# A change to a kernel

A Trainium2 kernel in raw Bass. Each change is traced through the code before it is run; then its result is given, and at the end why.

## The inputs

From the reference program:

~~~python
D_MODEL = 2048
BATCH = 1
SEQ = 256
DEPTH = 1
D_MIX = D_MODEL
HG_DK = 128
HG_DV = 128
HG_WIDTH = D_MIX // 2
HG_HEADS = HG_WIDTH // HG_DV
HG_QK = HG_HEADS * HG_DK
GDN_DK = 128
GDN_DV = 128
GDN_WIDTH = D_MIX - HG_WIDTH
GDN_HEADS = GDN_WIDTH // GDN_DV
GDN_QK = GDN_HEADS * GDN_DK
CONV_K = 4
CHUNK = 64
D_FF = 4 * D_MODEL
N_MOD = 6
EPS = 1e-6
HG_COLS = 2 * HG_QK + 2 * HG_WIDTH
GDN_CONV_CH = 2 * GDN_QK + GDN_WIDTH
GDN_COLS = GDN_CONV_CH + GDN_WIDTH + 2 * GDN_HEADS
IN_COLS = HG_COLS + GDN_COLS
HEAD_DIM = 64
Q_BLOCK = 128
RMS_EPS = 1e-6
MASK_VALUE = -1e30
ALIBI_MAX_EXP = 8.0
FOX_HEADS = 7
NSA_HEADS = 8
NSA_KV_GROUPS = 2
NSA_CMP_LEN = 32
NSA_CMP_STRIDE = 16
NSA_SEL_BLOCK = 64
NSA_TOP_N = 16
NSA_WINDOW = 512
NSA_FORCE_SCORE = 1e4
DIL_CONFIGS = ((128, 1), (512, 4), (2048, 16))
DIL_HEADS_PER_GROUP = 3
DIL_HEADS = DIL_HEADS_PER_GROUP * len(DIL_CONFIGS)
DIFF_HEADS = 4
DIFF_QK_DIM = 64
DIFF_V_DIM = 2 * DIFF_QK_DIM
NSA_KV = NSA_KV_GROUPS * HEAD_DIM
def setup_inputs(seed=0):
    out = dict(first_inputs(seed))
    for name, value in second_inputs(seed + 1).items():
        if name != "x":
            out[name + "_2"] = value
    return out
def setup_inputs(seed=0):
    import zlib
    import numpy as np
    out = dict(_drawn_inputs(seed))
    spreads = {}
    factors = {'post_mix_norm': 3.46,
     'pre_ffn_norm': 3.545,
     'post_ffn_norm': 3.823,
     'hg_norm': 4.441,
     'gdn_norm': 5.573,
     'ada_b_2': 2.953,
     'norm_mix_g_2': 8.0,
     'norm_ffn_g_2': 8.0,
     'fox_f_bias_2': 40.287,
     'nsa_cmp_pos_2': 7.829,
     'diff_lambda_2': 6.421,
     'diff_subln_g_2': 49.244,
     'final_norm_g_2': 21.22}
    for name, (base, spread) in spreads.items():
        noise = np.random.default_rng([zlib.crc32(name.encode()), seed]).standard_normal(out[name].shape)
        drawn = base * np.exp(spread * noise) if base else spread * noise
        out[name] = __import__('jax').numpy.asarray(drawn.astype(out[name].dtype))
    for name, factor in factors.items():
        out[name] = (out[name] * factor).astype(out[name].dtype)
    return out
~~~

## The kernel

This version passes the check below. Parts that the changes do not touch are left out, as marked.

~~~python
from contextlib import ExitStack
import numpy as np
import concourse.bass as bass
from concourse import mybir
ALU = mybir.AluOpType
ACT = mybir.ActivationFunctionType
AX = mybir.AxisListType
F32 = mybir.dt.float32
F32R = mybir.dt.float32r
I32 = mybir.dt.int32
P = 128
SEQ = 256
TT = SEQ // P
D = 2048
KT = D // P
# ... lines 16 to 19 left out
KG = 4
CW = 512
NT = CW // P
HH = 8
# ... lines 24 to 51 left out
class Stream:
    def __init__(self, source, unit, turns, first):
        self.source, self.unit, self.turns, self.first = source, unit, turns, first
        self.by_rows = False
        self.groups = unit * turns
def by_columns(w, chunk0=0):
    v = w.rearrange("(g k p) n -> p g k n", p=P, k=KG)
    return lambda i, q: v[:, q % 4, :, bass.ds((i * 2 + (q // 4 + chunk0)) * CW, CW)]
COLUMN_ORDER = [HF // HH, HQ // HH, GQ // HH, GK // HH, GV // HH, HI // HH, HG // HH, GG // HH]
def by_rows(w):
    v = w.rearrange("(g k p) n -> p g k n", p=P, k=KG // 2)
    return lambda i, q: v[:, q, :, 2 * CW * COLUMN_ORDER[i]:2 * CW * (COLUMN_ORDER[i] + 1)]
def refill(sp, core, stream, i, q):
    slot = q % RING
    if isinstance(i, int):
        g = stream.first + stream.unit * i + q
        slot = g % RING
        if g >= RING:
            sp.wait_ge(core.used, g - RING + 1)
    else:
        sp.wait_ge(core.used, i * stream.unit + (stream.first + q - RING + 1))
    src = stream.source(i, q)
    ring = core.rows_ring if stream.by_rows else core.ring
    sp.dma_start(ring[:, slot, 0:src.shape[1], 0:src.shape[2]], src).then_inc(core.landed[slot], 16)
def prefetch(sp, core, stream):
    for g in range(RING):
        refill(sp, core, stream, g // stream.unit, g % stream.unit)
def load_rest(sp, core, stream):
    if stream.unit % RING == 0:
        with sp.Fori(0, stream.turns - 1) as i:
            for q in range(RING, stream.unit):
                refill(sp, core, stream, i, q)
            for q in range(RING):
                refill(sp, core, stream, i + 1, q)
        for q in range(RING, stream.unit):
            refill(sp, core, stream, stream.turns - 1, q)
    else:
        for g in range(RING, stream.groups):
            refill(sp, core, stream, g // stream.unit, g % stream.unit)
# ... lines 91 to 104 left out
ASLOTS = 4
# ... lines 106 to 108 left out
ADA_BANK = 7
def ada_column(which, chunk):
    return NMOD * which + NT * chunk
def add_bias(nc, core, which, chunk, chunks, bank=ADA_BANK):
    at, n = NT * chunk, NT * chunks
    bias = (C_BADA, C_BADA2)[which] + at
    sums = ada_column(which, chunk)
    return nc.vector.tensor_tensor(core.mod[:, which, at:at + n], core.ps[:, bank, sums:sums + n],
                                   core.cols[:, bias:bias + n], ALU.add)
class Ada:
    def __init__(self, ctx, nc, core, parts, turns, slots=ASLOTS, ring=None, acc=None):
        self.slots, self.landed = slots, core.ada_landed[slots]
        self.nc, self.core, self.turns = nc, core, turns
# ... lines 122 to 129 left out
        self.ring = ring if ring is not None else sb(f"ada_weights_{self.chunks0}", [P, slots, AK, CW])
        self.acc = acc if acc is not None else sb(f"ada_sums_{self.chunks0}", [P, self.per_turn, 2, CW])
    def load(self, queue, i, q):
        w, _, chunk0, stride = self.parts[q // AGROUPS]
        queue.dma_start(self.ring[:, q % self.slots], w[:, q % AGROUPS, :, bass.ds((i * stride + chunk0) * CW, CW)]
                       ).then_inc(self.landed[q % self.slots], 16)
    def load_when_free(self, queue, i, q):
        steps = KT * self.per_turn
        queue.wait_ge(self.core.ada_steps, i * steps + (KT * self.chunks0 + AK * (q - self.slots + 1)))
        self.load(queue, i, q)
    def first_loads(self, queue):
        for q in range(self.slots):
            self.load(queue, 0, q)
    def other_loads(self, queue):
        n = self.per_turn * AGROUPS
        for load in range(self.slots, self.turns * n):
            self.load_when_free(queue, load // n, load % n)
    def multiply(self, dve, i):
        for s in range(self.per_turn * KT):
            self.step(dve, i, s)
    def step(self, dve, i, s):
        nc, core, n = self.nc, self.core, self.per_turn
        c, k = s // KT, s % KT
        which = self.parts[c][1]
        if s == 0:
            dve.wait_ge(core.ada_sums_taken, i * n + (self.chunks0 + 1))
        q = c * AGROUPS + k // AK
        if k % AK == 0:
            dve.wait_ge(self.landed[q % self.slots],
                        i * (16 * self.per_slot) + 16 * (self.landed0 + q // self.slots + 1))
        w = self.ring[:, q % self.slots, k % AK, :]
        acc = self.acc[:, c, k % 2, :]
        number = core.c_act[:, KT * which + k:KT * which + k + 1]
        if k < 2:
            ins = nc.vector.tensor_scalar(acc, w, number, None, ALU.mult)
        else:
            dve.wait_ge(core.ada_steps, i * (KT * n) + (KT * (self.chunks0 + c) + k - 1))
            ins = nc.vector.scalar_tensor_tensor(out=acc, in0=w, scalar=number, in1=acc, op0=ALU.mult,
                                                 op1=ALU.add)
        ins.then_inc(core.ada_steps, 1)
        if k == KT - 1:
            dve.wait_ge(core.ada_steps, i * (KT * n) + KT * (self.chunks0 + c + 1))
            nc.vector.tensor_tensor(self.acc[:, c, 0, :], self.acc[:, c, 0, :], self.acc[:, c, 1, :], ALU.add
                                    ).then_inc(core.ada_sums_ready, 1)
    def sum_part(self, pe, i, c, bank=ADA_BANK):
        nc, core = self.nc, self.core
        _, which, chunk0, stride = self.parts[c]
        pe.wait_ge(core.ada_sums_ready, i * self.per_turn + (self.chunks0 + c + 1))
        for j in range(NT):
            column = i * (NT * stride) + (ada_column(which, chunk0) + j)
            ins = nc.tensor.matmul(core.ps[:, bank, bass.ds(column, 1)], self.acc[:, c, 0, j * P:(j + 1) * P],
                                   core.ones[:, 0:1], start=True, stop=True, skip_group_check=True)
        ins.then_inc(core.ada_sums_taken, 1)
    def sum_partitions(self, pe, i):
        for c in range(self.per_turn):
            self.sum_part(pe, i, c)
    def add_biases(self, dve):
        dve.wait_ge(self.core.ada_sums_taken, self.chunks0 + self.turns * self.per_turn + 1)
# ... lines 188 to 194 stand in the diff
    g = stream.first + n
    kg, column = n % KG, NT * (n // KG)
    pe.wait_ge(core.landed[g % RING], 16 * (g // RING + 1))
    for k in range(KG):
        kt = KG * kg + k
        for j in range(NT):
            ins = nc.tensor.matmul(core.ps[:, PE_BANK, column + j:column + j + 1],
                                   core.ring[:, g % RING, k, j * P:(j + 1) * P], core.c_act[:, kt:kt + 1],
                                   start=(kt == 0 and j == 0), stop=(kt == KT - 1 and j == NT - 1),
                                   skip_group_check=True)
    ins.then_inc(core.used, 1)
def add_group_bias(nc, core, chunk):
    at, sums = NT * chunk, NT * PE_CHUNKS.index(chunk)
    return nc.vector.tensor_tensor(core.mod[:, 0, at:at + NT], core.ps[:, PE_BANK, sums:sums + NT],
                                   core.cols[:, C_BADA + at:C_BADA + at + NT], ALU.add)
def input_factors(nc, core, first, end):
    return nc.vector.scalar_tensor_tensor(
        out=core.aff[:, 0, first:end], in0=core.mod[:, 0, KT + first:KT + end], scalar=1.0,
        in1=core.cols[:, C_PREMIX + first:C_PREMIX + end], op0=ALU.add, op1=ALU.mult)
def scale_input(nc, core, n):
    for k in range(4 * n, 4 * n + 4):
        nc.vector.scalar_tensor_tensor(out=core.hT[:, k, :], in0=core.xT[:, k, :], scalar=core.aff[:, 0, k:k + 1],
                                       in1=core.rs[:], op0=ALU.mult, op1=ALU.mult).then_inc(core.scaled, 1)
def shift_input(nc, core, act, n):
    for k in range(4 * n, 4 * n + 4):
        act.wait_ge(core.scaled, k + 1)
        ins = nc.scalar.activation(core.hT[:, k, :], core.hT[:, k, :], ACT.Identity, bias=core.mod[:, 0, k:k + 1])
    return ins
SUMS_SETUP = 0
def phase_setup(nc, core, t, ada):
    pe_stream = core.streams["ada_first"]
# ... lines 226 to 229 left out
    with ExitStack() as ctx:
# ... lines 231 to 237 left out
        def _(sp):
            rows = lambda a, r: a.rearrange("l n -> (l n)").rearrange("(r p) -> r p", p=P)
            sp.dma_start(c_rows[0:KT], rows(t["c"], KT)).then_inc(c_in, 16)
            sp.dma_start(c_rows[KT:2 * KT], rows(t["c_2"], KT)).then_inc(c_in, 16)
            sp.dma_start(x_rows, t["x"][0].rearrange("(t p) f -> p t f", p=P)).then_inc(x_in, 16)
            for n in range(4):
                ada.load(sp, 0, n)
            prefetch(sp, core, pe_stream)
            for n in range(4, FIRST_ASLOTS):
                ada.load(sp, 0, n)
            loads, groups = len(DVE_CHUNKS) * AGROUPS, pe_stream.groups
            rest = loads - FIRST_ASLOTS - LAST_LOADS
            for g in range(RING, groups):
                refill(sp, core, pe_stream, g // pe_stream.unit, g % pe_stream.unit)
                at = g - RING
                for n in range(rest * at // (groups - RING), rest * (at + 1) // (groups - RING)):
                    ada.load_when_free(sp, 0, FIRST_ASLOTS + n)
            first_product = core.streams["in_1"]
            refill(sp, core, first_product, 0, 0)
            for n in range(loads - LAST_LOADS, loads):
                ada.load_when_free(sp, 0, n)
            refill(sp, core, first_product, 0, 1)
# ... lines 260 to 278 left out
        def _(act):
            def load(part, at, src):
                act.dma_start(vec_rows[at:at + src.shape[0], part, 0:src.shape[1]], src).then_inc(vec_in, 16)
            rows = lambda a: a.rearrange("l n -> (l n)").rearrange("(r p) -> r p", p=P)
            load(0, 0, rows(t["b_ada"]))
            for n, name in enumerate(("pre_mix_norm", "post_mix_norm", "pre_ffn_norm", "post_ffn_norm")):
                load(1, 16 * n, rows(t[name]))
            load(1, 64, t["hg_norm"])
            load(1, 65, t["gdn_norm"])
            load(1, 66, t["hg_lb_logits"].rearrange("l h d -> (l h) d"))
            load(2, 0, t["gdn_conv_w"][0].rearrange("k (c p) -> (k c) p", p=P))
            load(3, 0, rows(t["ada_b_2"]))
            load(4, 0, rows(t["norm_mix_g_2"]))
            load(4, 16, rows(t["norm_ffn_g_2"]))
            load(4, 32, t["diff_subln_g_2"])
            load(4, 33, t["final_norm_g_2"].rearrange("(r p) -> r p", p=P))
            pos = t["nsa_cmp_pos_2"][0].rearrange("a l d -> (a l) d")
            load(5, 0, pos)
# ... lines 297 to 322 left out
        def _(pe):
# ... lines 324 to 342 left out
            for g in range(pe_stream.groups):
                ada_group(nc, core, pe, g)
                if g in SUM_BEHIND_GROUP:
                    c = SUM_BEHIND_GROUP.index(g)
                    ada.sum_part(pe, 0, c, SUM_BANKS[c])
# ... lines 348 to 355 left out
        def _(dve):
            v = core.dve
            def steps(first, end):
                for n in range(first, end):
                    ada.step(dve, 0, n)
# ... lines 361 to 385 left out
            add_bias(nc, core, 0, 0, 1, SUM_BANKS[0])
            v.link(dve, add_bias(nc, core, 0, NT, 1, SUM_BANKS[1]))
# ... lines 388 to 391 left out
            add_bias(nc, core, 0, 1, 1, SUM_BANKS[2])
            v.link(dve, add_bias(nc, core, 0, NT + 1, 1, SUM_BANKS[3]))
# ... lines 394 to 417 left out
        self.nc, self.core, self.link, self.squares, self.points = nc, core, link, squares, points
# ... lines 419 to 443 left out
    def __init__(self, nc, core, link, at, square_points, sum_points, gained=None):
        self.nc, self.core, self.link, self.at, self.gained = nc, core, link, at, gained
# ... lines 446 to 478 left out
    def __init__(self, nc, core, link, gain, which, shift, scale, x_squares, y_squares=None, y=None, y_gain=None,
                 y_gate=None):
        self.nc, self.core, self.link = nc, core, link
# ... lines 482 to 512 left out
        nc, core, v = self.nc, self.core, self.core.dve
# ... lines 514 to 525 left out
        nc, core, link, hT = self.nc, self.core, self.link, self.core.hT
# ... lines 527 to 555 left out
def phase_split_product(nc, core, name, following, chunk_steps, ada=None, ada_turns=None, entry=None, leaving=None, late=None):
    st = core.streams[name]
# ... lines 558 to 560 left out
    per_chunk = st.unit // chunks
    tiles_per_turn = KG * st.unit
    wide = per_chunk > 4
    halves_of = lambda q: (q % 2, q // 2) if wide else (q // per_chunk, q % per_chunk)
    last_group = [st.unit - 2, st.unit - 1] if wide else [per_chunk - 1, 2 * per_chunk - 1]
# ... lines 566 to 570 left out
    with ExitStack() as ctx:
        with_ada = (ada_turns or st.turns) if ada else 0
        ring = None if wide else core.hT[:].rearrange("p a b -> p (a b)").rearrange(
            "p (s k n) -> p s k n", s=ASLOTS, k=AK)
        ada = Ada(ctx, nc, core, ada, with_ada, ring=ring) if ada else None
        x = ctx.enter_context(nc.sbuf_tensor(f"h_parts_{g0}", [P, depth if wide else KT, 2, SEQ], F32R))
        w = ctx.enter_context(nc.sbuf_tensor(f"weight_parts_{g0}", [P, depth, 2, CW], F32R))
# ... lines 578 to 586 left out
        def x_slot(i, kt):
            return (i * (KG * st.unit // 2) + kt) % depth if wide else kt
# ... lines 589 to 597 left out
        def empty(eng, which, i, c):
            on, step = chunk_steps[c]
            if on == which:
                for nt in range(NT):
                    tile_done(eng, i, c, nt)
                    step(eng, i, NT * c + nt, acc(c, nt)).then_inc(core.free[c], 1)
# ... lines 604 to 606 left out
        def _(sp):
            load_rest(sp, core, st)
            if following:
                prefetch(sp, core, core.streams[following])
        @block.scalar
        def _(act):
# ... lines 613 to 616 left out
            def high(i, q):
                fills = st.unit // RING
# ... lines 619 to 629 left out
            def turn(i, first=1):
                for q in range(first, st.unit):
# ... lines 632 to 680 left out
        def _(dve):
# ... lines 682 to 687 left out
            def low(i, q, with_sums):
                for k in range(0, KG, take):
# ... lines 690 to 703 left out
                    if with_sums and start <= q < st.unit - 1:
                        n, slots, at = (ada.per_turn * KT, KG * (st.unit - 1 - start) // take,
                                        (KG * (q - start) + k) // take)
                        for s in range(n * at // slots, n * (at + 1) // slots):
                            ada.step(dve, i, s)
            def turn(i, with_sums, first=1):
                for q in range(first, st.unit):
# ... lines 711 to 755 left out
        def _(pe):
            def turn(i, with_sums):
                for q in range(st.unit):
                    if leaving:
                        leaving.on_pe(pe, i, q)
                    if with_sums and q == st.unit - 1:
                        ada.sum_partitions(pe, i)
                    for k in range(KG):
# ... lines 764 to 780 left out
                        if k < KG - take:
                            pe.wait_ge(core.low_ready, i * ((KG - 1) * st.unit) + ((KG - 1) * (g0 + q) + k + 1))
                        else:
                            pe.wait_ge(core.used, i * st.unit + (st.first + q + 1))
# ... lines 785 to 830 left out
        before = self.at[name] - self.COUNT
# ... lines 832 to 838 left out
        self.banks, self.order, self.at = banks, [], {}
        self.claimed, self.released = {"act": 0, "dve": 0}, {"act": 0, "dve": 0}
        self.filled = ctx.enter_context(nc.semaphore(f"{name}_filled"))
        self.emptied = {e: ctx.enter_context(nc.semaphore(f"{name}_emptied_{e}")) for e in self.claimed}
    def claim(self, pe, name, engine):
        before = len(self.order) - len(self.banks)
        if before >= 0:
            by, n = self.order[before]
            pe.wait_ge(self.emptied[by], n)
        self.claimed[engine] += 1
        self.at[name] = len(self.order)
        self.order.append((engine, self.claimed[engine]))
        return self.bank(name)
    def release_of(self, name):
        return self.order[self.at[name]][1]
    def bank(self, name):
        return self.banks[self.at[name] % len(self.banks)]
    def wait_filled(self, eng, name):
        eng.wait_ge(self.filled, self.at[name] + 1)
        return self.bank(name)
    def releases(self, engine, name):
        self.released[engine] += 1
        assert self.order[self.at[name]] == (engine, self.released[engine])
        return self.emptied[engine]
class Pace:
    def __init__(self, programs):
        self.slot, self.programs = -1, programs
    def until(self, slot):
        while self.slot < slot:
            yield
    def at(self, slot):
# ... lines 870 to 881 stand in the diff
    TILES = KG * st.unit
    SLOTS = TILES * st.turns
    LAST = st.turns - 1
    turn_of = {group * HH: turn for turn, group in enumerate(COLUMN_ORDER)}
    flat = lambda a, n: big[:, a:a + n, :].rearrange("p a b -> p (a b)")
    q_all, k_all = flat(HQ, HH), flat(HF, HH)
    NL = len(LEVELS) + 1
    f0, x0 = list(core.claimed), core.split_phases
    level_slot = lambda l: LEVEL_SLOT + LEVEL_SLOTS * l
    fill_slot = lambda l, n: level_slot(l) + 8 + 2 * n
    value_slot = fill_slot(NL - 1, 4)
    head_slot = value_slot + 7
    mean_slot = head_slot + 8
    steps = ("sig_ready", "f_ready", "lf_ready", "k_ready", "scanned", "diff_ready", "exp_ready", "prod_ready",
             "sq_ready", "rs_ready", "silu_ready", "convolved", "conv_act", "qk_squared", "qk_rooted", "z_ready", "softplus", "gates_in",
             "last_shift")
    qk_fill_slots = [head_slot + n for n in (-3, -2, -1, 1, 3, 5, 7, 9)]
    rooted = lambda part: flat((HQ, HF)[part], HH)
    def place(k):
        return k // 2, k % 2, 2 * (k % 2) + k // 2
    with ExitStack() as ctx:
        s = {n: ctx.enter_context(nc.semaphore(n)) for n in steps}
        for_heads = Ring(ctx, nc, "hgrn_bank", (4, 5, 6))
        ring = flat(GG, HH).rearrange("p (s k n) -> p s k n", s=IN_1_ASLOTS, k=AK)
        x = ctx.enter_context(nc.sbuf_tensor("in_1_h_parts", [P, KT, 2, SEQ], F32R))
# ... lines 907 to 916 stand in the diff
        b = hT[:, HH:2 * HH, :].rearrange("p a b -> p (a b)")
        block = ctx.enter_context(nc.Block())
        def evicted(eng, columns):
            for c in range(2):
                eng.wait_ge(core.free[c], f0[c] + NT * (turn_of[columns] + 2))
        def acc(c, nt):
            return ps[:, 2 * c + nt // 2, (nt % 2) * SEQ:(nt % 2 + 1) * SEQ]
        @block.sync
        def _(sp):
            for g in range(RING, st.groups):
                i, q = g // st.unit, g % st.unit
# ... lines 928 to 934 stand in the diff
            def gates():
                yield from pace.until(GATE_SLOT)
                pe.wait_ge(s["gates_in"], 16)
                bank = for_heads.claim(pe, "gates", "act")
                for n in range(KT):
                    yield from pace.until(GATE_SLOT + n)
                    ins = nc.tensor.matmul(ps[0:2 * HH, bank, 0:SEQ], core.w_gates[:, n, :], hT[:, n, :],
                                           start=(n == 0), stop=(n == KT - 1), skip_group_check=True)
                ins.then_inc(for_heads.filled, 1)
                yield from pace.until(GATE_SLOT + KT + 8)
                pe.wait_ge(for_heads.emptied["act"], for_heads.release_of("gates"))
                bank = for_heads.claim(pe, "betas", "act")
                nc.tensor.matmul(ps[0:HH, bank, 0:SEQ], core.ident[0:2 * HH, HH:2 * HH], both_gates, start=True,
                                 stop=True, skip_group_check=True).then_inc(for_heads.filled, 1)
            def diagonal():
                for n in range(4):
                    yield from pace.until(72 + 2 * n)
                    if n == 0:
                        evicted(pe, HQ)
                        pe.wait_ge(s["k_ready"], 1)
                    bank = for_heads.claim(pe, ("diag", n), "dve")
                    for j in range(4):
                        at = n * 512 + j * P
                        ins = nc.tensor.matmul(ps[:, bank, j * P:(j + 1) * P], k_all[:, at:at + P],
                                               q_all[:, at:at + P], start=True, stop=True, skip_group_check=True)
                    ins.then_inc(for_heads.filled, 1)
            def level(l):
                for n in range(2 if l == 0 else 4):
                    yield from pace.until(fill_slot(l, n))
                    if n == 0:
                        pe.wait_ge(s["prod_ready"], l + 1)
# ... lines 966 to 987 left out
            def outputs():
                for n in range(4):
# ... lines 990 to 994 left out
                    for j in range(2):
# ... lines 996 to 998 left out
                        nc.tensor.matmul(out[:, 0:P], v0, A[:, h, 0, :], start=True, stop=True, skip_group_check=True)
                        nc.tensor.matmul(out[:, P:SEQ], v0, A[:, h, 2, :], start=True, stop=False,
                                         skip_group_check=True)
                        ins = nc.tensor.matmul(out[:, P:SEQ], v1, A[:, h, 1, :], start=False, stop=True,
# ... lines 1003 to 1012 left out
                for n in range(8):
                    yield from pace.until(qk_fill_slots[n])
                    pe.wait_ge(s["qk_squared"], n // 4 + 1)
                    bank = for_heads.claim(pe, ("ssq", n), "act")
                    nc.tensor.matmul(ps[:, bank, :], core.ones[:], rooted(n // 4)[:, 512 * (n % 4):512 * (n % 4) + 512],
                                     start=True, stop=True, skip_group_check=True).then_inc(for_heads.filled, 1)
            pace = Pace([gates(), diagonal()] + [level(l) for l in range(NL)]
                        + [values(), key_squares(), outputs(), mean_squares()])
            for slot in range(SLOTS):
                i, q, k = slot // TILES, slot % TILES // KG, slot % KG
                c, row, part = place(k)
                kt = 2 * q + row
                if i == 0 and c == 0 and kt % 4 == 0:
                    pe.wait_ge(core.x_low, KT * x0 + kt + 4)
                pe.wait_ge(core.high_ready, slot + 1)
                for nt in range(NT):
                    if kt == 0 and nt % 2 == 0:
                        pe.wait_ge(core.free[c], i * NT + (f0[c] + nt + 2))
                    nc.tensor.matmul(acc(c, nt), w[:, k, 0, nt * P:(nt + 1) * P], x[:, kt, 0, :],
                                     start=(kt == 0 and nt % 2 == 0), stop=False, skip_group_check=True)
                if k < KG - 1:
                    pe.wait_ge(core.low_ready, (KG - 1) * (slot // KG) + k + 1)
                else:
                    pe.wait_ge(core.used, st.first + slot // KG + 1)
                for nt in range(NT):
                    nc.tensor.matmul(acc(c, nt), w[:, k, 0, nt * P:(nt + 1) * P], x[:, kt, 1, :], start=False,
                                     stop=False, skip_group_check=True)
                    ins = nc.tensor.matmul(acc(c, nt), w[:, k, 1, nt * P:(nt + 1) * P], x[:, kt, 0, :], start=False,
                                           stop=(kt == KT - 1 and nt % 2 == 1), skip_group_check=True)
                    if kt == KT - 1 and nt == 1:
                        ins.then_inc(core.tile_ready, 1)
# ... lines 1044 to 1050 stand in the diff
        def _(pool):
            tapped = core.rs
            turn_ada.first_loads(pool)
            turn_ada.other_loads(pool)
            pool.wait_ge(core.x_low, KT * (x0 + 1))
            pool.wait_ge(for_heads.emptied["act"], for_heads.release_of("gates"))
            for part, first in ((0, 0), (1, 0), (2, HH)):
                if part == 1:
                    pool.wait_ge(s["conv_act"], 1)
                if part == 2:
                    pool.wait_ge(s["diff_ready"], NL)
                evicted(pool, GQ + part * HH)
                for j in range(HH):
                    src, to = big[:, GQ + part * HH + j, :], hT[:, first + j, :]
                    weight = lambda tap: core.cols[:, C_CONV + tap * 3 * HH + part * HH + j:
                                                   C_CONV + tap * 3 * HH + part * HH + j + 1]
                    nc.gpsimd.tensor_scalar(to, src, weight(3), None, ALU.mult)
                    for tap in (2, 1, 0):
                        back = 3 - tap
                        core.pool.link(pool, nc.gpsimd.tensor_scalar(tapped[:, back:SEQ], src[:, 0:SEQ - back],
                                                                     weight(tap), None, ALU.mult))
                        ins = nc.gpsimd.tensor_tensor(to[:, back:SEQ], to[:, back:SEQ], tapped[:, back:SEQ], ALU.add)
                        core.pool.link(pool, ins)
                pool.sem_inc(s["convolved"], 1)
        @block.scalar
        def _(act):
            def high_x(n):
                tiles = slice(4 * n, 4 * n + 4)
                if n == KT // 4 - 1:
                    act.wait_ge(s["last_shift"], 1)
                if n >= 2:
                    core.act.link(act, shift_input(nc, core, act, n))
                nc.scalar.activation(x[:, tiles, 0, :], hT[:, tiles, :], ACT.Copy).then_inc(core.x_high, 4)
            def empty(i, c):
                for nt in range(NT):
                    if nt < 2:
                        act.wait_ge(core.tile_ready, 2 * i + c + 1)
                    else:
                        act.wait_ge(core.parts_used, TILES * (i + 1) - 2 * (1 - c))
                    nc.scalar.activation(big[:, HH * COLUMN_ORDER[i] + NT * c + nt, :], acc(c, nt), ACT.Copy
                                         ).then_inc(core.free[c], 1)
            def gates():
                yield from pace.until(GATE_SLOT + KT + 5)
# ... lines 1094 to 1097 left out
                yield from pace.until(GATE_SLOT + KT + 12)
# ... lines 1099 to 1108 left out
            def forget_gates():
                yield from pace.until(GATE_SLOT + KT + 14)
# ... lines 1111 to 1130 left out
            def cross():
                for n in range(2):
                    yield from pace.until(fill_slot(0, n) + 5)
                    bank = for_heads.wait_filled(act, ("level", 0, n))
                    nc.scalar.activation(A[:, 4 * n:4 * n + 4, 2, :], ps[:, bank, :].rearrange("p (h t) -> p h t", h=4),
# ... lines 1136 to 1176 left out
            for slot in range(SLOTS):
                i, q, k = slot // TILES, slot % TILES // KG, slot % KG
# ... lines 1179 to 1187 left out
                if i and slot % TILES in (0, 2):
                    empty(i - 1, slot % TILES // 2)
# ... lines 1190 to 1194 left out
        def _(dve):
            v = core.dve
            def last_factors():
                dve.wait_ge(core.ada_sums_taken, len(DVE_CHUNKS) + 1)
                dve.wait_ge(core.used, st.first)
                v.mark(add_bias(nc, core, 0, 2, 1, SUM_BANKS[4]))
                for chunk in PE_CHUNKS:
# ... lines 1202 to 1204 left out
            def last_shift():
                dve.wait_ge(core.ada_sums_taken, turn_ada.chunks0 + 2)
                add_bias(nc, core, 0, TURN_CHUNK, 1).then_inc(s["last_shift"], 1)
# ... lines 1208 to 1237 left out
            def diagonal():
                for n in range(4):
                    yield from pace.until(77 + 2 * n)
                    bank = for_heads.wait_filled(dve, ("diag", n))
                    nc.vector.tensor_tensor(A[:, 2 * n:2 * n + 2, 0:2, :],
# ... lines 1243 to 1245 left out
            def level(l):
# ... lines 1247 to 1268 left out
                if l:
                    for n in range(4):
# ... lines 1271 to 1275 left out
                        nc.vector.copy_predicated(
                            A[:, 2 * n:2 * n + 2, 0:2, :],
# ... lines 1278 to 1294 left out
                        yield from pace.until(mean_slot + 20 + 2 * part + m)
                        half = slice(m * 1024, (m + 1) * 1024)
                        if m == 0:
                            dve.wait_ge(s["qk_rooted"], part + 1)
                        if part == 0:
                            nc.vector.scalar_tensor_tensor(out=keys[:, half], in0=keys[:, half],
                                                           scalar=float(P) ** -0.5, in1=rooted(part)[:, half],
                                                           op0=ALU.mult, op1=ALU.mult)
                        else:
                            nc.vector.tensor_tensor(keys[:, half], keys[:, half], rooted(part)[:, half], ALU.mult)
                for m in range(2):
                    yield from pace.until(mean_slot + 25 + m)
                    half = slice(m * 1024, (m + 1) * 1024)
                    if m == 0:
                        dve.wait_ge(s["silu_ready"], 1)
                        dve.wait_ge(v.sem, scaled)
                    v.mark(nc.vector.tensor_tensor(o[:, half], o[:, half], silu[:, half], ALU.mult))
            def forget_gates():
                a, r5, r4 = core.gates[:, 0:SEQ], gate_work[:, 0:SEQ], gate_work[:, SEQ:2 * SEQ]
                yield from pace.until(GATE_SLOT + KT + 10)
                dve.wait_ge(for_heads.emptied["act"], 1)
                v.link(dve, nc.vector.tensor_scalar(r5, a, core.gdn_cols[:, 1:2], None, ALU.add))
                v.link(dve, nc.vector.tensor_scalar(r4, r5, -1.0, None, ALU.mult))
                nc.vector.tensor_tensor(r4, r4, r5, ALU.min).then_inc(s["z_ready"], 1)
                yield from pace.until(GATE_SLOT + KT + 20)
                dve.wait_ge(s["softplus"], 1)
                v.link(dve, nc.vector.scalar_tensor_tensor(out=r4, in0=r5, scalar=0.0, in1=r4, op0=ALU.max,
                                                           op1=ALU.add))
                v.link(dve, nc.vector.tensor_scalar(r4, r4, core.gdn_cols[:, 3:4], None, ALU.mult))
                for c in range(TT):
                    ins = nc.vector.tensor_tensor_scan(a[:, c * P:(c + 1) * P], core.ones[0:HH, :],
                                                       r4[:, c * P:(c + 1) * P], 0.0, ALU.mult, ALU.add)
                v.link(dve, ins)
            pace = Pace([forget(), forget_gates(), diagonal()] + [level(l) for l in range(NL)] + [gated()])
            step_slot = lambda n: 2 + 3 * n // 2
            for slot in range(SLOTS):
                i, k = slot // TILES, slot % KG
                g, part = slot // KG, place(k)[2]
                dve.wait_ge(core.high_ready, slot + 1)
                ins = nc.vector.tensor_tensor(w[:, k, 1, :], core.ring[:, g % RING, part, :],
                                              w[:, k, 0, :].bitcast(F32), ALU.subtract)
                ins.then_inc(core.used if k == KG - 1 else core.low_ready, 1)
                for n in X_LOW_SLOTS.get(slot, ()):
                    low_x(n)
                if slot == 3:
                    last_factors()
                    scale_input(nc, core, 2)
                if slot == 5:
                    scale_input(nc, core, 3)
# ... lines 1344 to 1349 stand in the diff
                    if i and step_slot(n) == slot % TILES:
# ... lines 1351 to 1356 stand in the diff
    for c in range(2):
        core.claimed[c] += NT * st.turns
def phase_gdn(nc, core, w_ada):
    big, ps = core.big, core.ps
    flat = lambda a, n: big[:, a:a + n, :].rearrange("p a b -> p (a b)")
    blocks = lambda a: flat(a, HH).rearrange("p (n t) -> p n t", t=P)
    q_all, k_all = flat(GQ, HH), flat(GK, HH)
    inv_levels = list(reversed(LEVELS))[1:]
    NI = len(inv_levels)
    uses = [(("rows", h), "act") for h in range(2)] + [("columns", "dve")]
    uses += [(("rows", h), "act") for h in range(2, 4)] + [(("kk", n), "dve") for n in range(2)]
    uses += [(("rows", h), "act") for h in range(4, HH)] + [(("kk", n), "dve") for n in range(2, 4)]
    for half in range(2):
        uses += [(("nt", n), "dve") for n in range(2 * half, 2 * half + 2)]
        uses += [(("v", n), "act") for n in range(2 * half, 2 * half + 2)]
    uses += [(("kt", n), "act") for n in range(2)]
    for l in range(NI):
        uses += [(("p", l, n), "act") for n in range(4)]
        for n in range(4):
            uses += [(("d", l, n), "dve")] if l < NI - 1 else []
            uses += [(("dt", l, n), "dve")]
        uses += [(("qk", n), "dve") for n in range(4)] if l == 0 else []
    uses += [(("vn0", n), "act") for n in range(2)] + [(("s", n), "act") for n in range(2)]
    uses += [(("ks", n), "dve") for n in range(2)] + [(("vn1", n), "act") for n in range(2)]
    uses += [(("o", n), "act") for n in range(4)] + [(("ss", n), "act") for n in range(4)]
    with ExitStack() as ctx:
        banks = Banks(ctx, nc, uses)
        n_act = {name: banks.order[banks.at[name]][1] for name, e in uses if e == "act"}
        n_dve = {name: banks.order[banks.at[name]][1] for name, e in uses if e == "dve"}
        sem = lambda n: ctx.enter_context(nc.semaphore(n))
        silu_ready, eg_ready, \
# ... lines 1388 to 1403 left out
        ada = Ada(ctx, nc, core, [(w_ada, 0, chunk, 1) for chunk in GDN_CHUNKS], 1)
        steps, points = KT * len(GDN_CHUNKS) - FRONT_STEPS, 4 * NI
# ... lines 1406 to 1411 left out
        def _(pool):
# ... lines 1413 to 1418 left out
            for n in reversed(range(len(LEVELS))):
                level_mask(nc, core, pool, low_mask, 1, n)
                made[n] = core.pool.n
                if n in (4, 2):
                    for load in range(4 + (4 - n), 6 + (4 - n)):
                        ada.load_when_free(pool, 0, load)
            for load in range(8, len(GDN_CHUNKS) * AGROUPS):
                ada.load_when_free(pool, 0, load)
# ... lines 1427 to 1483 left out
        def _(pe):
# ... lines 1485 to 1571 left out
            ada.sum_partitions(pe, 0)
            keep_warm(nc, core, pe, 40)
        @block.vector
        def _(dve):
# ... lines 1576 to 1606 left out
            for step in range(4):
                ada.step(dve, 0, step)
# ... lines 1609 to 1618 left out
            ada.step(dve, 0, 4)
            ada.step(dve, 0, 5)
# ... lines 1621 to 1632 left out
            for l, L in enumerate(inv_levels):
                m = LEVELS.index(L)
                dve.wait_ge(core.pool.sem, made[m])
                for n in range(4):
# ... lines 1637 to 1647 left out
                    for step in range(steps * point // points, steps * (point + 1) // points):
                        ada.step(dve, 0, FRONT_STEPS + step)
# ... lines 1650 to 1713 left out
def phase_write_out(nc, core, link, x_squares, out):
# ... lines 1715 to 1718 left out
    with ExitStack() as ctx:
# ... lines 1720 to 1768 left out
        def _(sp):
            rows = out[0].rearrange("(t p) f -> p t f", p=P)
            for n in range(4):
                t, f = n % 2, 1024 * (n // 2)
                if t == 0:
                    sp.wait_ge(copied_act, 2 * (n // 2) + 2)
                else:
                    sp.wait_ge(copied_dve, 2 * (n // 2) + 2)
                sp.dma_start(rows[:, t, f:f + 1024], y[:, t, f:f + 1024]).then_inc(stored, 16)
            sp.wait_ge(stored, 64)
# ... lines 1779 to 1870 left out
def phase_mixer(nc, core, entry, mix, t, w_ada_2):
    st = core.streams["in_2"]
# ... lines 1873 to 1887 left out
    with ExitStack() as ctx:
# ... lines 1889 to 1894 left out
        w = sb("in_2_weight_parts", [P, KG, 2, CW], F32R)
# ... lines 1896 to 1916 left out
        def _(sp):
            for g in range(RING, st.groups):
                refill(sp, core, st, g // TURN, g % TURN)
            prefetch(sp, core, core.streams["out_2"])
# ... lines 1921 to 2219 left out
        def _(pool):
# ... lines 2221 to 2240 left out
            for step in range(KT * MOD_CHUNKS):
                n, k = step // KT, step % KT
                if step >= MOD_RING:
                    pool.wait_ge(s["mod_steps"], step - MOD_RING + 1)
                pool.dma_start(mod_ring[:, step % MOD_RING, :], v[:, k, (MOD_CHUNK + n) * CW:(MOD_CHUNK + n + 1) * CW]
                               ).then_inc(mod_landed[step % MOD_RING], 16)
        @block.vector
        def _(dve):
# ... lines 2249 to 2327 left out
            def modulation(n):
                for k in range(KT):
                    yield from pace.until(MOD_SLOT + MOD_SLOTS * n + MOD_STEPS * k // KT)
                    step = KT * n + k
# ... lines 2332 to 2334 left out
                    dve.wait_ge(mod_landed[step % MOD_RING], 16 * (step // MOD_RING + 1))
                    if k < 2:
                        nc.vector.tensor_scalar(mod_acc[:, k, :], mod_ring[:, step % MOD_RING, :], number, None, ALU.mult
                                                ).then_inc(s["mod_steps"], 1)
                    else:
                        dve.wait_ge(s["mod_steps"], step - 1)
                        nc.vector.scalar_tensor_tensor(
                            out=mod_acc[:, k % 2, :], in0=mod_ring[:, step % MOD_RING, :], scalar=number,
# ... lines 2343 to 2455 left out
        self.nc, self.core = nc, core
# ... lines 2457 to 2493 left out
def build(nc, t, out):
    with ExitStack() as ctx:
        core = Core()
        sb = lambda name, shape, dt=F32: ctx.enter_context(nc.sbuf_tensor(name, shape, dt))
        sem = lambda name: ctx.enter_context(nc.semaphore(name))
        core.ps = ctx.enter_context(nc.psum_tensor("accumulators", [P, 8, 512], F32))
        core.xT = sb("x_t", [P, KT, SEQ])
        core.hT = sb("h_t", [P, KT, SEQ])
        core.big = sb("wide", [P, 64, SEQ])
        core.ring = sb("weights", [P, RING, KG, CW])
        core.rows_ring = core.ring[:].rearrange("p s k n -> p s (k n)").rearrange("p s (k n) -> p s k n", n=2 * CW)
        core.cols = sb("small_vectors", [P, N_VEC])
        core.mod = sb("modulation", [P, 2, NMOD])
        core.c_act = sb("c_act", [P, 2 * KT])
        core.aff = sb("affine", [P, 1, KT])
        core.rs = sb("inv_rms", [P, SEQ])
        core.ident, core.ones = (sb(n, [P, P]) for n in ("ident", "ones"))
        core.pick = sb("pick", [HH, HH, P])
        core.eps, core.one = sb("eps", [P, 1]), sb("one", [P, 1])
        core.used = sem("weights_used")
        core.landed = [sem(f"weights_landed_{s}") for s in range(RING)]
        core.free = [sem("low_accumulators_free"), sem("high_accumulators_free")]
        core.tile_ready, core.relu_steps = sem("tile_ready"), sem("relu_steps")
        core.act, core.dve, core.pool = (Chain(sem(f"{n}_steps")) for n in ("scalar", "vector", "pool"))
        core.x_high, core.x_low, core.high_ready, core.low_ready, core.parts_used = (
            sem(n) for n in ("x_high_ready", "x_low_ready", "high_ready", "low_ready", "parts_used"))
        core.split_groups, core.split_phases = 0, 0
        core.tiles_ready_n, core.claimed = 0, [0, 0]
        core.ada_chunks = 0
        core.norm_sems = [sem(n) for n in ("squares_ready", "sums_ready", "root_ready")]
        core.scaled = sem("input_scaled")
        core.ada_landed = {n: [sem(f"ada_landed_{n}_{s}") for s in range(n)] for n in (IN_1_ASLOTS, ASLOTS, FIRST_ASLOTS)}
        core.ada_landed_n = {IN_1_ASLOTS: 0, ASLOTS: 0, FIRST_ASLOTS: 0}
        core.ada_steps, core.ada_sums_ready, core.ada_sums_taken = (
            sem(f"ada_{n}") for n in ("steps", "sums_ready", "sums_taken"))
        core.streams, at = {}, 0
# ... lines 2530 to 2532 left out
        w_ada, w_ada_2 = t["w_ada"][0], t["ada_w_2"][0]
        first = w_ada.rearrange("(g k p) n -> p g k n", p=P, k=KG)
        for name, source, unit, turns in (
                ("ada_first", lambda i, q: first[:, q, :, PE_CHUNKS[i] * CW:(PE_CHUNKS[i] + 1) * CW], KG,
                 len(PE_CHUNKS)),
# ... lines 2538 to 2540 left out
                ("ff_2", lambda i, q: w_ff2[:, q // 2, :, bass.ds((i * 2 + q % 2) * CW, CW)], 4 * TURN, 2),
                ("in_2", in_2_source(t["w_in_2"][0]), TURN, 7),
                ("out_2", by_columns(t["w_out_2"][0]), TURN, 2),
                ("gate_up", lambda i, q: gate[:, q, :, bass.ds(i * CW, CW)] if q < 4 else
                 up[:, q - 4, :, bass.ds((i * 2) * (CW // 2), CW)], TURN, 11),
                ("down", lambda i, q: w_down[:, q // 2, :, bass.ds((i * 2 + q % 2) * CW, CW)], 22, 2)):
            core.streams[name] = Stream(source, unit, turns, at)
            at += unit * turns
        core.streams["in_1"].by_rows = True
        def into_squared(dst, squares):
            def step(eng, i, tile, acc):
                k = i * (2 * NT) + tile
                squares.square(k, acc)
                return nc.scalar.activation(dst[:, k, :], acc, ACT.Copy)
            return step
        def add_to_x(gate):
            def step(eng, i, tile, acc):
                k = i * (2 * NT) + tile
                x = core.xT[:, bass.ds(k, 1), :].rearrange("p a b -> p (a b)")
                return nc.vector.scalar_tensor_tensor(out=x, in0=acc, scalar=core.mod[:, 1, bass.ds(k + gate, 1)],
                                                      in1=x, op0=ALU.mult, op1=ALU.add)
            return step
# ... lines 2563 to 2566 left out
        def on(engine, step):
            return [(engine, step)] * 2
        mixing = ctx.enter_context(ExitStack())
        for_mixing = lambda name, shape: mixing.enter_context(nc.sbuf_tensor(name, shape, F32))
        core.lb = for_mixing("lower_bounds", [P, 2, HH])
        core.up_mask = for_mixing("up_mask", [P, len(LEVELS), P])
        core.gates = for_mixing("gates", [HH, 2 * SEQ])
        core.gdn_cols = for_mixing("gdn_cols", [HH, 4])
        core.w_gates = for_mixing("w_gates", [P, KT, 2 * HH])
        with ExitStack() as setup:
            ada = Ada(setup, nc, core, [(w_ada, 0, chunk, 1) for chunk in DVE_CHUNKS], 1, FIRST_ASLOTS)
            phase_setup(nc, core, t, ada)
        phase_in_1(nc, core, w_ada, t["w_in"])
        phase_gdn(nc, core, w_ada)
# ... lines 2581 to 2588 left out
        phase_split_product(nc, core, "out_1", "ff_1", on("act", into_squared(y, y_squares)),
                            ada=[(w_ada, 0, 18, 1)], leaving=y_squares)
# ... lines 2591 to 2595 left out
        phase_split_product(nc, core, "ff_2", "in_2", on("act", into_squared(core.hT, y_squares)),
                            ada=[(w_ada, 0, 20, 2), (w_ada, 0, 21, 2), (w_ada_2, 1, 8, 2), (w_ada_2, 1, 9, 2)], leaving=y_squares)
# ... lines 2598 to 2618 left out
INPUTS = ["x", "c", "w_ada", "b_ada", "pre_mix_norm", "post_mix_norm", "pre_ffn_norm", "post_ffn_norm", "w_in",
# ... lines 2620 to 2635 left out
~~~

## The check

Each version is built for the chip and then run in the instruction-level simulator with its race detector on. The run must end, and the outputs must be finite and agree with the reference within bounds. A version can fail by a data race, a semaphore race, a deadlock, NaN or inf, wrong values, a read of memory that it has not written, or a refusal by the build. The simulator fills memory that was never written with NaN and refuses most reads of bytes that still belong to an earlier tile.

## Change 1, to the kernel above

~~~diff
--- before.py
+++ after.py
@@ -188,7 +188,7 @@
         for _, which, chunk0, stride in self.parts:
             for i in range(self.turns):
                 add_bias(self.nc, self.core, which, chunk0 + i * stride, 1)
-PE_CHUNKS, PE_BANK, TURN_CHUNK = (6, 7), 6, 3
+PE_CHUNKS, PE_BANK, TURN_CHUNK, SECOND_TURN_CHUNK = (6, 7), 6, 3, 15
 DVE_CHUNKS = (0, 4, 1, 5, 2)
 def ada_group(nc, core, pe, n):
     stream = core.streams["ada_first"]
@@ -870,12 +870,12 @@
         self.slot = slot
         for program in self.programs:
             next(program, None)
-GDN_CHUNKS, FRONT_STEPS = (15, 16, 17), 6
+GDN_CHUNKS, FRONT_STEPS = (16, 17), 6
 AFTER_REFILL = {2: (2, 3), 3: (4,), 4: (5,), 5: (6, 7), 6: (8,), 7: (9,)}
 X_HIGH_SLOTS = {0: (0,), 3: (1,), 6: (2,), 22: (3,)}
 X_LOW_SLOTS = {0: (0,), 3: (1,), 8: (2,), 23: (3,)}
 LEVEL_SLOT, LEVEL_SLOTS, TURN_STEP_SLOT = 78, 15, 7
-ADA_SUM_SLOT, TURN_SUM_SLOT, GATE_SLOT = 28, 18, 28
+ADA_SUM_SLOT, TURN_SUM_SLOT, SECOND_SUM_SLOT, GATE_SLOT = 28, 18, 31, 28
 def phase_in_1(nc, core, w_ada, w_in):
     st = core.streams["in_1"]
     big, ps, hT = core.big, core.ps, core.hT
@@ -907,10 +907,10 @@
         w = ctx.enter_context(nc.sbuf_tensor("in_1_weight_parts", [P, KG, 2, CW], F32R))
         X = ctx.enter_context(nc.sbuf_tensor("scaled", [P, 2, HH * SEQ], F32))
         A = ctx.enter_context(nc.sbuf_tensor("attn_t", [P, HH, 3, P], F32))
-        turn_ada = Ada(ctx, nc, core, [(w_ada, 0, TURN_CHUNK, 1)], 1, ASLOTS,
+        turn_ada = Ada(ctx, nc, core, [(w_ada, 0, TURN_CHUNK, 1), (w_ada, 0, SECOND_TURN_CHUNK, 1)], 1, ASLOTS,
                        X[:].rearrange("p a b -> p (a b)").rearrange("p (s k n) -> p s k n", s=ASLOTS, k=AK),
-                       A[:, 0:HH, :, :].rearrange("p h c t -> p (h c t)")[:, 0:2 * CW].rearrange(
-                           "p (c z n) -> p c z n", c=1, z=2))
+                       A[:, 0:HH, :, :].rearrange("p h c t -> p (h c t)")[:, 0:4 * CW].rearrange(
+                           "p (c z n) -> p c z n", c=2, z=2))
         ada = Ada(ctx, nc, core, [(w_ada, 0, 2 * NT, 1)], LAST, IN_1_ASLOTS, ring)
         gate_work = A[0:HH, 0:2, :, :].rearrange("p h c t -> p (h c t)")
         both_gates = A[0:2 * HH, 2:4, :, :].rearrange("p h c t -> p (h c t)")[:, 0:SEQ]
@@ -928,7 +928,10 @@
                 refill(sp, core, st, i, q)
                 for n in AFTER_REFILL.get(q, ()):
                     if 1 <= i + n // st.unit < st.turns:
-                        ada.load_when_free(sp, i - 1 + n // st.unit, n % st.unit)
+                        if g < st.unit:
+                            ada.load(sp, 0, n % st.unit)
+                        else:
+                            ada.load_when_free(sp, i - 1 + n // st.unit, n % st.unit)
             prefetch(sp, core, core.streams["out_1"])
         @block.tensor
         def _(pe):
@@ -1044,7 +1047,9 @@
                 ins.then_inc(core.parts_used, 1)
                 pace.at(slot)
                 if slot == TURN_SUM_SLOT:
-                    turn_ada.sum_partitions(pe, 0)
+                    turn_ada.sum_part(pe, 0, 0)
+                if slot == SECOND_SUM_SLOT:
+                    turn_ada.sum_part(pe, 0, 1)
                 if i and slot % TILES == ADA_SUM_SLOT:
                     ada.sum_partitions(pe, i - 1)
         @block.gpsimd
@@ -1344,6 +1349,8 @@
                 for n in range(KT):
                     if TURN_STEP_SLOT + 13 * n // 16 == slot:
                         turn_ada.step(dve, 0, n)
+                    if TURN_SUM_SLOT + 2 + 13 * n // 16 == slot:
+                        turn_ada.step(dve, 0, KT + n)
                 if slot == TURN_SUM_SLOT + 3:
                     last_shift()
                 for n in range(KT):
@@ -1351,6 +1358,7 @@
                         ada.step(dve, i - 1, n)
                 pace.at(slot)
             ada.add_biases(dve)
+            add_bias(nc, core, 0, SECOND_TURN_CHUNK, 1)
     core.split_groups += st.groups
     core.split_phases += 1
     core.tiles_ready_n += 2 * st.turns
~~~

### Trace

1. Hunks in order.
   - Constants: adds `SECOND_TURN_CHUNK` = 15.
   - Constants: `GDN_CHUNKS` loses 15, and `SECOND_SUM_SLOT` = 31 is added.
   - `turn_ada`: two parts (chunks 3 and 15). The ring stays in `X`; sums widen to `A` floats 0:2048.
   - SP: in turn 0 the `ada` loads become plain `ada.load`, with no wait on `ada_steps`.
   - PE: `sum_part(pe, 0, 0)` after slot 18 and `sum_part(pe, 0, 1)` after slot 31, into bank 7.
   - DVE: steps 16..31 of `turn_ada` at slots `20 + 13*n//16`.
   - DVE end: `add_bias` for chunk 15.

2. Sizes. `X` has 2*8*256 = 4096 floats, and 4 slots of AK*512 give AK = 2, so AGROUPS = 8. `ring` over `flat(GG, HH)` has 2048 floats, so IN_1_ASLOTS = 2. `A` has 8*3*128 = 3072 floats, and 4*CW = 2048 fits. Part 0 sums sit at floats 0:1024 and part 1 at 1024:2048. No allocation grows here.

3. Do the new sums collide with the gates' work area? `gate_work` is floats 0:768 and `both_gates` is 768:1024. Part 1 starts at 1024, so they are disjoint. `diagonal` on DVE writes `A` from slot 77, long after PE's read following slot 31. The printed uses leave the region free.

4. Chunk bookkeeping, before against after: 5+1+7+3 = 16 and 5+2+7+2 = 16. `ada.chunks0` becomes 7 and GDN's becomes 14. `ada` covers chunks 8..14 (LAST = 7), so 15 is taken once, by `turn_ada`. The constructor's counter lines are left out; other phases already pass several parts.

5. Pool loads for `turn_ada`: `other_loads` covers 4..15, waiting for `ada_steps >= 80 + 2*(q - 3)`. Load 4 needs 82, load 8 needs 90 and load 15 needs 104. Step s reads q = c*8 + k//2, so s = 16 reads load 8 in slot 0, and s = 31 reads load 15 in slot 3. Load 15 needs 24 steps, reached at DVE slot 20 + 13*7//16 = 25. DVE's `landed` count is 16*(landed0 + q//4 + 1), so each slot sees four loads, each issued only after the preceding pair of reads completed. No two loads of one slot are in flight together. Pool reaches its convolutions after that, and these already need the gates, whose ACT side starts no sooner than slot 49.

6. DVE steps. Part 0 runs at slots 7..19. Part 1: n = 0 and 1 at slot 20, n = 2 at 21, n = 8 at 26, n = 15 at 20 + 195//16 = 32. For n = 2 the wait is 16*6 + 2 - 1 = 97, met by step 16's completion. The final add waits for 112, which is all 32 steps. `ada.step(…, 0)` runs at slot 32 + 2 = 34, so the shared counter is advanced by one engine in order. Its wait `ada_sums_taken >= 8` (seven sums plus the initial one implied by the other thresholds) is met by the sum behind PE slot 31.

7. Does PE stopping after slot 31 for a DVE step in slot 32 close a cycle? PE waits `ada_sums_ready >= 7`. DVE slot 32 waits `high_ready >= 33`, so ACT must reach slot 32. There `empty(0, 0)` needs `tile_ready >= 1`, given at PE slot 29 (q = 7, k = 1, kt = 15), and `parts_used >= 32 - 2 = 30`, also reached at slot 29. The four-deep `w` needs slot 28 released. All precede the new PE wait, and slot 31's `parts_used` increment is issued before it. DVE runs the turn step before `pace.at(32)`. The cycle does not form. Slot 18 against 19 keeps the same one-slot distance.

8. Does SP stall, given chunks0 = 7? The old form for loads 0 and 1 would ask for 110 and 112, the latter only at DVE slot 32. The new branch removes that at g = 6 and g = 7: `ada.load(sp, 0, 0)` and `(0, 1)`, and n = 2..7 are skipped because i + 0 < 1. At g = 10, load 2 waits 112 + 2 = 114, met at DVE slot 35, inside group 8, which is already refilled. Load 3 waits 116, met at slot 38 in group 9. SP keeps ahead of its consumers.

9. Do the unwaited loads overwrite something live? They are the first contents of slots 0 and 1, in the GG area of `big`. GG is the last column group, with its accumulators evicted at the end, and the printed turn 0 code does not use it. Setup's use of `big` is left out. The phase starts new tensors in space freed by setup, with pool writing `X` at once without a wait, so the phase boundary already has to carry such ordering. Each landing semaphore gets one +16 before its wait, so no partial counts mix.

10. Bank 7. DVE's `last_shift` at slot 21 waits 7 and reads columns 12..15. Its wait is unchanged and follows part 0 only. PE's write of columns 60..63 waits for `ada_sums_ready` 7, produced by DVE at slot 32 after that read; the Trainium skill says the VectorE queue is strict FIFO. No collision. `start=True` clears written bits, not data, per the Trainium skill's PSUM page, and each one-column product is complete in itself, so chunk 3 and later columns keep their values. Accumulators use banks 0..3 and `for_heads` uses 4..6.

11. End of phase. `add_biases` waits 7 + 7 + 1 = 15, after every bank 7 sum of the phase, and columns 60..63 were summed earlier. `add_bias` writes `mod` 60..63, disjoint from 32..59. It has one PSUM operand and one SBUF operand, legal for VectorE.

12. `X` lifetime. The last ring read is now DVE slot 32, not slot 19. Can `forget` overwrite `X` earlier? It needs turn 0's HF columns, whose second half is evicted by ACT at slot 34. From slot 36, ACT's reuse of `w` needs `parts_used` 33, and PE gives that only after its slot 31 sum, hence after step 31. A write by ACT at slots 34 or 35 would lack this link; those lines are left out. The printed level work starts at 78.

13. GDN: 16 loads and 32 steps, six of them in front, so `steps` = 26. The slot layout fits seven levels, so NI = 6 and points = 24. Pool load 7 waits for 8 steps; points 0 and 1 add 26*1//24 = 1 and 26*2//24 = 2, reaching 8 within l = 0. That level needs only `made[5]`, recorded before pool's loads at n = 4 and n = 2. Loads 4..6 need 2, 4 and 6 steps, all in front. Step 0 waits `ada_sums_taken >= 15`, already reached. The final bound 26*24//24 runs every step, and no cycle appears.

14. Weighing: counters, sums, slots and biases agree throughout. The riskiest new access is the ring read in `X` at DVE slot 32, closed for ACT work from slot 36 by PE's `pe.wait_ge(core.ada_sums_ready, …)` before its next `parts_used`. The unguarded GG loads come next. The forecast is that the version passes, with a data race in left-out lines as the remaining risk.

Verdict before the run: it passes the check (chance of passing: 80 in 100).

### Result

The version passed the check.

## Why change 1 passed

A near version deadlocked:

~~~text
DeadlockException: Deadlock detected!
simulate(): machine quiescent with 43 timeline(s) still parked — deadlock:
  core 0 I-1420: parked on SemWait { wait: SyncWait { sync_type: semaphore, id: 112, ant_name: Some("high_ready"), wait_mode: sem_ge_imm, wait_value: Some(29), wait_reg: None }, receive_overhead_ns: 29 }
  core 0 I-1439: parked on Dev
~~~

From that version to this one:

~~~diff
--- before.py
+++ after.py
@@ -876,5 +876,5 @@
 X_LOW_SLOTS = {0: (0,), 3: (1,), 8: (2,), 23: (3,)}
 LEVEL_SLOT, LEVEL_SLOTS, TURN_STEP_SLOT = 78, 15, 7
-ADA_SUM_SLOT, TURN_SUM_SLOT, SECOND_SUM_SLOT, GATE_SLOT = 28, 18, 41, 28
+ADA_SUM_SLOT, TURN_SUM_SLOT, SECOND_SUM_SLOT, GATE_SLOT = 28, 18, 31, 28
 def phase_in_1(nc, core, w_ada, w_in):
     st = core.streams["in_1"]
@@ -929,5 +929,8 @@
                 for n in AFTER_REFILL.get(q, ()):
                     if 1 <= i + n // st.unit < st.turns:
-                        ada.load_when_free(sp, i - 1 + n // st.unit, n % st.unit)
+                        if g < st.unit:
+                            ada.load(sp, 0, n % st.unit)
+                        else:
+                            ada.load_when_free(sp, i - 1 + n // st.unit, n % st.unit)
             prefetch(sp, core, core.streams["out_1"])
         @block.tensor
@@ -1048,5 +1051,5 @@
                 if slot == SECOND_SUM_SLOT:
                     turn_ada.sum_part(pe, 0, 1)
-                if i and slot % TILES == ADA_SUM_SLOT + (2 if i == 1 else 0):
+                if i and slot % TILES == ADA_SUM_SLOT:
                     ada.sum_partitions(pe, i - 1)
         @block.gpsimd
@@ -1329,5 +1332,5 @@
                 v.link(dve, ins)
             pace = Pace([forget(), forget_gates(), diagonal()] + [level(l) for l in range(NL)] + [gated()])
-            step_slot = lambda i, n: 11 + 21 * n // 16 if i == 1 else 2 + 3 * n // 2
+            step_slot = lambda n: 2 + 3 * n // 2
             for slot in range(SLOTS):
                 i, k = slot // TILES, slot % KG
@@ -1347,10 +1350,10 @@
                     if TURN_STEP_SLOT + 13 * n // 16 == slot:
                         turn_ada.step(dve, 0, n)
-                    if TURN_SUM_SLOT + 5 + n == slot:
+                    if TURN_SUM_SLOT + 2 + 13 * n // 16 == slot:
                         turn_ada.step(dve, 0, KT + n)
                 if slot == TURN_SUM_SLOT + 3:
                     last_shift()
                 for n in range(KT):
-                    if i and step_slot(i, n) == slot % TILES:
+                    if i and step_slot(n) == slot % TILES:
                         ada.step(dve, i - 1, n)
                 pace.at(slot)
~~~

The tight place is the SP queue in turn 0, where `ada` loads sit between weight refills. After refill 6, `AFTER_REFILL` gives n = 8, which is load 0. `load_when_free` would wait for `ada_steps` 16*7 + 2*(0 - 2 + 1) = 110, the 30th `turn_ada` step.

In the near version that step runs at DVE slot 18 + 5 + 13 = 36. SP therefore never issues refill 7, which covers slots 28 to 31, and DVE never reaches slot 36. The message fits: a wait for `high_ready` 29, which is slot 28. The other parked instructions are cut off.

The new spacing alone would put the 30th step at slot 20 + 10 = 30, still too late. The branch `if g < st.unit: ada.load(sp, 0, n % st.unit)` drops both waits, 110 and 112. It is safe on the printed lines because these are the first contents of two slots in the GG area, evicted last.

Load 2, after refill 10, needs 114. The new `step_slot` gives it at slot 35. The near one gives it at slot 32 + 12 = 44, in group 11, which SP would not yet have refilled: a second cycle, not run alone.

Before the change chunks0 was 6, so load 0 asked for 94, met at slot 17. The deciding rule is from the code: SP issues in order, so a wait ahead of a refill must not need work behind that refill.

On a chip. No chip run of this version is shown, and a pass in the simulator leaves that open.

The trace in hindsight. The forecast was right. Step 8 decided it: it derived 110 and 112, named the branch that removes them, and checked 114 at slot 35 and 116 at slot 38. It did not follow the old form through to the stopped refill 7. Step 7 closed the PE and DVE handshake at slots 31 and 32. Steps 4 (the constructor's counters), 9 (the phase boundary and setup's use of `big`), 12 (ACT at slots 34 and 35, and its reuse of `w`) and 13 (the level count) rested partly on left-out lines. The pass shows no checker failure from any of them.

To carry over. When work is added ahead of a shared step counter, recompute each threshold a refill queue waits for. Find the slot where the count is reached, and compare it with the first slot that needs the next refill on that queue.
